# A change to a kernel

A Trainium2 kernel in raw Bass. Each change is traced through the code before it is run; then its result is given, and at the end why.

## The inputs

From the reference program:

~~~python
D_MODEL = 1024
BATCH = 1
SEQ = 256
DEPTH = 1
N_MEM = 256
EPS = 1e-6
HEAD_DIM = 64
DIL_PATTERNS = ((128, 1), (512, 4), (2048, 16))
N_GROUPS = len(DIL_PATTERNS)
ATTN_SLOTS = 4
ATTN_HEADS = N_GROUPS * ATTN_SLOTS
ATTN_WIDTH = ATTN_HEADS * HEAD_DIM
ATTN_OUT = ATTN_SLOTS * HEAD_DIM
ROT_DIM = HEAD_DIM // 4
ROPE_THETA = 500000.0
CONV_WIDTH = 768
CONV_K = 3
MEM_HEADS = 4
MEM_HEAD_DIM = 128
MEM_WIDTH = MEM_HEADS * MEM_HEAD_DIM
N_BRANCH = 3
IN_SIZES = (ATTN_WIDTH, ATTN_WIDTH, ATTN_WIDTH, CONV_WIDTH, CONV_WIDTH, CONV_WIDTH,
            MEM_WIDTH, N_BRANCH * D_MODEL)
IN_COLS = sum(IN_SIZES)
IN_SPLITS = tuple(int(c) for c in np.cumsum(IN_SIZES)[:-1])
N_EXPERT_GROUPS = 4
EXPERTS_PER_GROUP = 8
N_EXPERTS = N_EXPERT_GROUPS * EXPERTS_PER_GROUP
TOP_K = 2
EXPERT_FF = 512
MOE_BLOCK = 256
GRID_W = 64
CTX_LEN = 256
D_MIX = 2 * D_MODEL
SSD_WIDTH = D_MIX // 2
SSD_HEAD_DIM = 64
SSD_HEADS = SSD_WIDTH // SSD_HEAD_DIM
SSD_GROUPS = 2
SSD_STATE = 128
def setup_inputs(seed=0):
    out = dict(first_inputs(seed))
    for name, value in second_inputs(seed + 1).items():
        if name != "x":
            out[name + "_2"] = value
    return out
def setup_inputs(seed=0):
    import zlib
    import numpy as np
    out = dict(_drawn_inputs(seed))
    spreads = {}
    factors = {'g_mem': 8.0,
     'g_qn_attn': 6.019,
     'g_kn_attn': 4.198,
     'g_qn_mem': 8.0,
     'g_kn_mem': 4.044,
     'b_router_group': 23.408,
     'b_router_expert': 27.01,
     'ctx_2': 3.821,
     'c_ctx_2': 3.101,
     'b_ada_2': 3.05,
     'conv_b_ssd_2': 64.0,
     'd_skip_ssd_2': 64.0,
     'norm_w_ssd_2': 12.024,
     'norm_w_gdn_2': 2.727,
     'ln2_b_2': 2.856,
     'g_ffn': 3.724}
    for name, (base, spread) in spreads.items():
        noise = np.random.default_rng([zlib.crc32(name.encode()), seed]).standard_normal(out[name].shape)
        drawn = base * np.exp(spread * noise) if base else spread * noise
        out[name] = __import__('jax').numpy.asarray(drawn.astype(out[name].dtype))
    for name, factor in factors.items():
        out[name] = (out[name] * factor).astype(out[name].dtype)
    return out
~~~

## The kernel

This version passes the check below. Parts that the changes do not touch are left out, as marked.

~~~python
from contextlib import ExitStack
import concourse.bass as bass
import numpy as np
from concourse import mybir
F32 = mybir.dt.float32
I32 = mybir.dt.int32
ALU = mybir.AluOpType
ACT = mybir.ActivationFunctionType
AX = mybir.AxisListType
P = 128
D = 1024
KD = D // P
SEQ = 256
NT = SEQ // P
MAIN, FIVE, THREE, FOUR, TWO = (0, 1, 2, 3, 4, 5), (0, 1, 2, 3, 4), (5, 6, 7), (0, 1, 2, 3), (4, 5)
CTX_GAP = 3
STATE_FREE = ("rows", "gram", "rep", "cross", "expand")
SLOTS = 6
SLOT = 2048
LENT = {6: (28664, "ga12"), 7: (30712, "ga12"), 8: (2048, "ga20"), 9: (18048, "ga9")}
PAIRS = [(g, u) for u in range(SLOTS) for g in range(u)] + [(6, 7), (8, 9)]
WIDE = 512
EPS = 1e-6
LN_EPS = 1e-5
FAR = -1e30
HEADS, DH = 12, 64
DILATIONS = (1, 4, 16)
BAND = 64
ROT = DH // 8
CONV_TILES = 768 // P
MEM_HEADS, MEM_DH = 4, 128
GROUPS, PER_GROUP, FF = 4, 8, 512
EXPERTS = GROUPS * PER_GROUP
CAP = 32
QUADS = EXPERTS // 4
UNPLACED = 1000.0
FF_TILES = FF // P
THETA = 500000.0
ROUND = 1.5 * 2.0 ** 23
TURN = (6.28125, 0.001934051513671875, 2 * np.pi - 6.28125 - 0.001934051513671875)
GRID = 64
ROWS = SEQ // GRID
CHUNKS = 4
SSD_HEADS, SSD_P, SSD_G, SSD_N = 16, 64, 2, 128
GDN_HEADS, GDN_DH = 8, 128
TAPS = 5
FFN = 2816
FFN_TILES = FFN // P
ALPHA = 2.0 ** 0.25
CTX_PAD = SEQ + TAPS - 1
ROW_PAD = GRID + TAPS - 1
LAT_PAD = ROWS * ROW_PAD
COLS_A = {"g_mix": (0, 8), "g_mem": (8, 8), "g_ffn": (16, 8), "w_conv": (24, 18),
          "conv_b_ssd_2": (42, 12), "conv_w_ssd_2": (54, 60), "c_ctx_2": (114, 8)}
ROWS_A = 122
COLS_B = {"conv_w_gdn_2": (0, 120), "c_2": (120, 8)}
ROWS_B = 128
class TileOrder:
    def __init__(self):
        self.count = 0
        self.at = {}
        self.used = [0] * 8
        self.opened = {}
    def place(self, key, banks):
        assert key not in self.at, key
        turn = self.opened.get(banks, 0)
        self.opened[banks] = turn + 1
        bank = banks[turn % len(banks)]
        self.at[key] = (None, bank, self.used[bank])
        self.used[bank] += 1
        return self.at[key]
    def close(self, key):
        _, bank, turn = self.at[key]
        self.at[key] = (self.count, bank, turn)
        self.count += 1
def expert_phases():
    phases = [("start", 0.0)]
    for e in range(EXPERTS):
        phases += [(f"gate_up_a {e}", 1.8), (f"gate_up_b {e}", 1.8)]
        if e:
            phases.append((f"down {e - 1}", 1.9))
        phases.append((f"turn {e}", 0.3))
        if e % 4 == 1 and e // 4 + 1 < QUADS:
            phases.append((f"gather {e // 4 + 1}", 3.7))
        if e % 4 == 1 and e // 4:
            phases.append((f"scatter {e // 4 - 1}", 3.5))
    return phases + [("end", 5.0)]
# ... lines 88 to 94 stand in the diff
                order.append((phase, m + 1))
    return order
def context_phases():
    delta = {"rows": 2.4, "gram": 2.0, "rep": 3.6, "kS": 1.9, "M": 3.8, "u": 1.9, "M2": 1.9, "t": 1.9, "w": 1.9, "x": 1.9,
             "v": 1.9, "out": 1.9, "cross": 0.0, "expand": 0.0}
    phases = []
    for n in range(28):
        phases.append((f"channel{n}", 4.0 if CTX_GAP <= n < 26 else 0.5))
        if n == 1:
            phases.append(("decays", 1.0))
        if n == 3:
            phases.append(("cum", 0.5))
    phases.append(("squares", 1.0))
    phases += [(f"ssd{m}", 1.8) for m in range(4)]
    first = {"rows": 4.0, "gram": 4.0, "rep": 4.0, "kS": 10.0}
    return phases + [(f"{phase} {m}", first.get(phase, delta[phase]) if m == 0 else delta[phase])
                     for phase, m in delta_phases(range(4))]
def mixed_schedule():
    experts, context = expert_phases(), context_phases()
    total = sum(cost for _, cost in context)
    order, given, taken = [], 0.0, 0
    for i, (phase, _) in enumerate(experts):
        order.append(("expert", phase))
        while taken < len(context) and given + context[taken][1] / 2 <= total * (i + 1) / (len(experts) - 4):
            paired = context[taken][0] in [f"channel{n}" for n in range(CTX_GAP + 1, 26, 2)]
            for name, cost in context[taken:taken + 1 + paired]:
                order.append(("context", name))
                given += cost
            taken += 1 + paired
    return order + [("context", phase) for phase, _ in context[taken:]]
def weight_stream(schedule):
    before = ["in0", "in1", "in2", "in3", "in4", "in9", "mk0", "mk1"]
    before += [f"in{i}" for i in (5, 6, 7, 8, 10, 11, 12, 13, 14, 15)]
    before += ["ad0", "ad1", "ad2", "ad3", "pc0", "pc1", "pa", "pm", "wo0", "wo1"]
    mixed = ["cx0", "cx1"]
    for stream, phase in schedule:
        kind, _, i = phase.partition(" ")
        if kind.startswith("gate_up"):
            mixed += [f"g{kind[-1]}{i}", f"u{kind[-1]}{i}"]
        if kind == "down":
            mixed += [f"da{i}", f"db{i}"]
        if kind.startswith("channel") and CTX_GAP <= int(kind[7:]) < 26:
            name = f"cx{int(kind[7:]) // 2}"
            if name not in mixed:
                mixed.append(name)
    mixed += [f"da{EXPERTS - 1}", f"db{EXPERTS - 1}"]
    after = ["xb0", "xb1", "xb2", "k0", "k1", "v0", "v1", "q0", "q1", "gt0", "gt1", "z0", "z1"]
    after += [f"ad{i}" for i in range(4, 12)] + [f"w2{i}" for i in range(4)]
    after += [f"{w}{i}" for i in range(6) for w in ("fg", "fu")] + [f"fd{i}" for i in range(6)]
    return before, mixed, after
SCHEDULE = mixed_schedule()
def two_block_kernel(nc, a, out):
    before_experts, mixed_names, after_experts = weight_stream(SCHEDULE)
    ctx = ExitStack()
    with ctx:
        def sb(name, shape, dt=F32):
            return ctx.enter_context(nc.sbuf_tensor(name, shape, dt))
        def sem(name):
            return ctx.enter_context(nc.semaphore(name))
        ring_flat = sb("ring", [P, SLOTS * SLOT])
        ring = ring_flat[:, :].rearrange("p (s n) -> p s n", s=3)
        x = sb("x", [P, NT, D])
        const = sb("const", [P, 10, P])
        ident, ones, upto, since, below, above, blk16, off_below, off_above, slot_row = (const[:, i, :] for i in range(10))
        cols = sb("cols", [P, 2 * P])
        head_gain = sb("head_gain", [P, 2, DH])
        mem_gain = sb("mem_gain", [P, 2, MEM_DH])
        router_b = sb("router_b", [P, GROUPS + EXPERTS])
        router_w = sb("router_w", [P, KD, GROUPS + EXPERTS])
        gate_bias = sb("gate_bias", [P, 48])
        decay_rate = sb("decay_rate", [P, 48])
        d_skip = sb("d_skip", [P, SSD_HEADS])
        gdn_gain = sb("gdn_gain", [P, GDN_DH])
        stats = sb("stats", [P, 64])
# ... lines 169 to 202 left out
        S = at(28684, 3, 2, SEQ)
# ... lines 204 to 217 left out
        placeT = at(12288, QUADS, SEQ)
# ... lines 219 to 290 left out
        qT = at(20096, GDN_HEADS, SEQ)
# ... lines 292 to 294 left out
        k_junk = [at(30732, NT, GDN_HEADS, P), at(27616, NT, GDN_HEADS, P)]
        ssd_state = [at(16000 + 1024 * d, SSD_G, 512) for d in range(2)]
        gdn_state = [at(2048 + 1024 * d, GDN_HEADS, P) for d in range(2)]
# ... lines 298 to 305 left out
        def delta_buffers(wide, keys, triangle, MT_at, M2_at, U_at, T_at, K_at, QK_at, small_at):
            return {"spread": at(wide, 16, GDN_HEADS, 16), "rep": at(wide, 16, GDN_HEADS, 16), "XT": at(wide, GDN_HEADS, P),
                    "kT": at(keys, GDN_HEADS, P), "A": at(triangle, GDN_HEADS, P), "MT": at(MT_at, GDN_HEADS, P),
                    "M2T": at(M2_at, GDN_HEADS, P), "U": at(U_at, GDN_HEADS, P), "T": at(T_at, GDN_HEADS, P),
                    "M": at(K_at, GDN_HEADS, P), "k_rest": at(K_at, GDN_HEADS, P), "QK": [at(place, GDN_HEADS, P) for place in QK_at],
                    "rows": at(small_at, GDN_HEADS, 16), "Y": at(small_at + 128, 16, GDN_HEADS), "step": at(small_at + 256, 16, GDN_HEADS),
                    "pairs": at(small_at + 384, GDN_HEADS, 32)}
# ... lines 313 to 316 left out
        q_square = at(33152, GDN_HEADS, P)
# ... lines 318 to 329 left out
        filled = sem("filled")
# ... lines 331 to 338 left out
        def wait_drained(eng, key):
            _, bank, turn = order.at[key]
            eng.wait_ge(drained[bank], turn + 1)
# ... lines 342 to 358 left out
        def unit_source(name):
# ... lines 360 to 362 left out
            if kind in ("ga", "gb", "ua", "ub"):
                half = slice(4 * (kind[1] == "b"), 4 * (kind[1] == "b") + 4)
# ... lines 365 to 457 left out
        MOD_PHASES = ["cross 4", "expand 4", "kS 4", "v 4", "v 5", "v 6", "u 7", "w 7", "v 7"]
# ... lines 459 to 509 left out
        def row_group(d, q):
            return slice(4 * q, 4 * q + 4), (0, 4 * q)[d], (4 * q + 4, 16)[d]
        def gdn_pe(pe, steps, open_tile, transposes):
            for phase, m in delta_phases(steps):
                d, ci, c = STEPS[m]
                side, t = c // NT, c % NT
                tok, b, state = slice(t * P, (t + 1) * P), delta[side], gdn_state[d]
# ... lines 517 to 521 left out
                def of(name):
                    return lambda head: b[name][:, head, :]
                if phase == "rows":
                    pe.wait_ge(s["kn_ready"], c + 1)
                    for h in range(0 if m in SAME_KEYS else 2):
                        transposes(("gkT", m, h), [k_gdn[side][:, t, head * P:(head + 1) * P] for head in range(4 * h, 4 * h + 4)])
                    for h in range(2):
                        transposes(("gR", m, h), [cum[side][:, d, t, 16 + head:17 + head].to_broadcast([P, P])
                                                  for head in range(4 * h, 4 * h + 4)])
                if phase == "gram":
# ... lines 532 to 534 left out
                if phase == "cross":
                    for h in range(2 if side else 0):
                        eight("gQK", h, of("kT"), lambda head: qT[:, head, tok])
                if phase == "rep":
                    pe.wait_ge(s["spread_ready"], m + 1)
                    for q in range(4):
                        rows, lo, hi = row_group(d, q)
                        dst = open_tile(("gRep", m, q))[:, 0:32 * (hi - lo)]
                        nc.tensor.matmul(dst, blk16, b["spread"][:, rows, :, lo:hi], start=True, stop=True).then_inc(filled, 1)
                if phase == "kS" and ci:
                    for h in range(2):
                        wait_drained(pe, ("gS", m - 2, h))
                        eight("gK", h, of("kT"), lambda head: state[:, head, :])
                if phase == "M":
                    pe.wait_ge(s["XT_ready"], m + 1)
                    for h in range(2):
                        pe.wait_ge(s["off_ready"], 2 * m + h + 1)
                        eight("gM", h, of("XT"), of("A"))
                        eight("gMT", h, of("A"), of("XT"))
                if phase == "u":
                    for h in range(2):
                        if ci:
                            pe.wait_ge(s["r_ready"], 2 * (m - 2) + h + 1)
                            eight("gu", h, of("XT"), of("T"))
                        else:
                            pe.wait_ge(s["kv_ready"], 2 * m + h + 1)
                            eight("gu", h, of("XT"), of("U"))
                if phase == "M2":
                    for h in range(2):
                        wait_drained(pe, ("gM", m, h))
                        wait_drained(pe, ("gMT", m, h))
                        eight("gM2", h, of("M"), of("MT"))
# ... lines 567 to 575 left out
                if phase == "x":
# ... lines 577 to 579 left out
                    for h in range(2 if side else 0):
                        eight("go1", h, lambda head: qT[:, head, tok], lambda head: state[:, head, :])
# ... lines 582 to 585 left out
                if phase == "out":
                    for h in range(2):
                        wait_drained(pe, ("gv", m, h))
                        if side:
                            wait_drained(pe, ("gQK", m, h))
                            eight("go2", h, lambda head: b["QK"][m % 2][:, head, :], of("U"))
# ... lines 592 to 618 left out
        def second_block_pe(pe, open_tile, unit, used, transposes, product, tokens_by_weights, split_product):
# ... lines 620 to 648 left out
            for i, m in enumerate(LATENT):
                d, ci, c = STEPS[m]
                tok = slice((c - 2) * P, (c - 1) * P)
# ... lines 652 to 655 left out
                for q in range(4):
                    dst = open_tile(("ssd_rows", m, q))
                    for j in range(4):
                        last = nc.tensor.transpose(dst[:, j * P:(j + 1) * P],
                                                   cum[1][:, d, c - 2, 4 * q + j:4 * q + j + 1].to_broadcast([P, P]), ident)
# ... lines 661 to 668 left out
                if i == 3:
                    assert next(delta_steps) == "rows 4"
                    gate_tiles(GATES[6:7])
                    assert next(delta_steps) == "gram 4"
                    gate_tiles(GATES[7:8])
                    assert next(delta_steps) == "rep 4"
# ... lines 675 to 693 left out
            def mod_sum(tile):
# ... lines 695 to 697 left out
                nc.tensor.matmul(psum[:, 7, :], ad_pick[:, 0:1].to_broadcast([P, P]), ad_part, start=True, stop=True)\
                  .then_inc(s["mod_filled"], 1)
            def q_sums(t):
                pe.wait_ge(s["q_square_ready"], t + 1)
                dst = open_tile(("q_sums", t))
                for h in range(GDN_HEADS):
# ... lines 704 to 712 left out
            for phase in delta_steps:
# ... lines 714 to 719 left out
                if phase in ("M2 4", "M2 5"):
# ... lines 721 to 758 left out
            def hidden_tiles(kind, i, w, j, c, t, last_of):
                ch = slice(256 * j + c * P, 256 * j + (c + 1) * P)
                tok = slice(0, SEQ) if t is None else slice(t * P, (t + 1) * P)
# ... lines 762 to 841 left out
        def key_squares_act(eng, side):
# ... lines 843 to 845 left out
            for t in range(NT):
                for h in range(GDN_HEADS):
                    nc.scalar.activation(k_junk[side][:, t, h, :], k_gdn[side][:, t, h * P:(h + 1) * P],
                                         ACT.Square, accum_out=k_root[side][:, t, h:h + 1]).then_inc(s["k_sums"], 1)
        def gdn_act(eng, steps):
            for phase, m in delta_phases(steps):
# ... lines 852 to 871 left out
                if phase == "rep":
                    wait_filled(eng, ("gRep", m, 3))
                    for q in range(4):
                        rows, lo, hi = row_group(d, q)
                        part = wait_filled(eng, ("gRep", m, q))[:, 0:32 * (hi - lo)]
                        nc.scalar.copy(b["rep"][:, rows, :, lo:hi], part.rearrange("p (i h j) -> p i h j", i=4, h=GDN_HEADS))\
                          .then_inc(drain_of(("gRep", m, q)), 1)
                if phase == "kS" and ci:
                    for h in range(2):
# ... lines 881 to 883 left out
                        for i in range(4):
                            head = 4 * h + i
                            ins = nc.scalar.activation(b["T"][:, head, :], src[:, i * P:(i + 1) * P], ACT.Copy,
                                                       scale=beta_cum[side][:, d, t, head:head + 1])
                        ins.then_inc(drain_of(("gK", m, h)), 1)
                if phase == "M":
                    for h in range(2):
                        out4("gM", h, "M")
# ... lines 892 to 895 left out
                if phase == "M2":
# ... lines 897 to 981 left out
        def decays_dve(eng, side, step, link):
# ... lines 983 to 985 left out
            step(v.tensor_tensor(raw[side][:, :, 0:32], src[:, :, 0:32],
                                 gate_bias[:, 0:32].unsqueeze(1).to_broadcast([P, NT, 32]), ALU.add))
            v.tensor_tensor(raw[side][:, :, 32:48], src[:, :, 48:64],
                            gate_bias[:, 32:48].unsqueeze(1).to_broadcast([P, NT, 16]), ALU.add).then_inc(drain_of(("dta", side)), 1)
# ... lines 990 to 998 left out
            for first, n, place_at in ((0, 16, 0), (32, 8, 16)):
                for d in range(2):
                    part = slice(first + n * d, first + n * d + n)
                    v.tensor_tensor(log_a[side][:, :, d, place_at:place_at + n], soft[side][:, :, part],
                                    decay_rate[:, part].unsqueeze(1).to_broadcast([P, NT, n]), ALU.mult)\
# ... lines 1004 to 1031 left out
                src = pad[side][:, n % 3, tap_i:tap_i + width]
                if tap_i == 0:
                    link(v.tensor_scalar(dst, src, w, None, ALU.mult))
                elif tap_i < TAPS - 1:
                    link(v.scalar_tensor_tensor(dst, src, w, dst, ALU.mult, ALU.add))
                else:
                    v.scalar_tensor_tensor(dst, src, w, dst, ALU.mult, ALU.add).then_inc(s["conv_ready"], 1)
        def turned_dve(eng, side, n):
            if is_turned(side, n):
                key = ("turned", side, n)
                src = wait_filled(eng, key)[:, 0:SEQ].rearrange("p (t d) -> p t d", t=NT)
                nc.vector.tensor_copy(turned_out(side, n), src).then_inc(drain_of(key), 1)
        ssd_heads = lambda ap: ap.rearrange("p (h d) -> p h d", d=SSD_P)
        def ssd_state_dve(eng, m, link, spread):
            v = nc.vector
            d, ci, c = STEPS[m]
            side, t, state = c // NT, c % NT, ssd_state[STEPS[m][0]]
            for g in range(SSD_G):
                key = ("state", m, g)
                if ci:
                    link(v.tensor_tensor(ssd_heads(state[:, g, :]), ssd_heads(state[:, g, :]),
                                         spread(total[side][:, d, t, 8 * g:8 * g + 8], 8, SSD_P), ALU.mult))
                    src = wait_filled(eng, key)
                    v.tensor_tensor(state[:, g, :], src, state[:, g, :], ALU.add).then_inc(drain_of(key), 1)
                else:
                    v.tensor_copy(state[:, g, :], wait_filled(eng, key)).then_inc(drain_of(key), 1)
        gdn_heads = lambda ap: ap.rearrange("p (h d) -> p h d", d=GDN_DH)
        def gdn_dve(eng, steps, link, spread):
            v = nc.vector
            for phase, m in delta_phases(steps):
                d, ci, c = STEPS[m]
                side, t = c // NT, c % NT
                b = delta[side]
                halves = [(h, slice(4 * h, 4 * h + 4)) for h in range(2)]
                def four(key, h):
                    return wait_filled(eng, (key, m, h)).rearrange("p (h c) -> p h c", h=4)
                if phase == "rows":
                    for which, clip in (("A", ALU.max), ("QK", ALU.min))[:1 + side]:
                        dst = b["A"] if which == "A" else b["QK"][m % 2]
                        for h, heads in halves:
                            src = four("gR", h)
                            for i in range(4):
                                ins = v.tensor_scalar(dst[:, 4 * h + i, :], src[:, i, :],
                                                      cum[side][:, d, t, 16 + 4 * h + i:17 + 4 * h + i], 0.0, ALU.subtract, clip)
                            if which == "A" and side:
                                ins.then_inc(s["gdn_clipped"], 1)
                            else:
                                ins.then_inc(drain_of(("gR", m, h)), 1)
                if phase == "gram":
                    for h, heads in halves:
                        eng.wait_ge(s["gdn_decay"], 2 * m + h + 1)
                        src = four("gKK", h)
                        for i in range(4):
                            head = 4 * h + i
                            ins = v.scalar_tensor_tensor(b["A"][:, head, :], src[:, i, :], beta[side][:, t, 8 * d + head:8 * d + head + 1],
                                                         b["A"][:, head, :], ALU.mult, ALU.mult)
                        ins.then_inc(drain_of(("gKK", m, h)), 1)
                    for h, heads in halves:
                        wait_drained(eng, ("gKK", m, h))
                    for q in range(4):
                        part = slice(32 * q, 32 * q + 32)
                        ins = v.tensor_copy(b["pairs"][part, :, :], b["A"][part, :, part])
                    link(ins)
                    link(v.tensor_scalar(b["rows"], b["pairs"][:, :, 0:16], odd_16[:, 0:1], None, ALU.mult))
                    link(v.scalar_tensor_tensor(b["rows"], b["pairs"][:, :, 16:32], odd_16[:, 1:2], b["rows"], ALU.mult, ALU.add))
                    if m not in (0, 4):
                        wait_filled(eng, ("gu", m - 1, 1))
                    rows = b["rows"].rearrange("p h j -> p (h j)")
                    v.tensor_tensor(b["spread"].rearrange("p i h j -> p i (h j)"), rows.unsqueeze(1).to_broadcast([P, 16, P]),
                                    unit_16.unsqueeze(2).to_broadcast([P, 16, P]), ALU.mult).then_inc(s["spread_ready"], 1)
                if phase == "cross":
                    for h, heads in halves if side else ():
                        key, part = ("gQK", m, h), b["QK"][m % 2][:, heads, :]
                        eng.wait_ge(s["gdn_maskedT"], 2 * (m - 4) + h + 1)
# ... lines 1106 to 1115 stand in the diff
                        wait_drained(eng, ("gK", m, h))
                        eng.wait_ge(s["kv_ready"], 2 * m + h + 1)
                        v.tensor_tensor(b["T"][:, heads, :], b["U"][:, heads, :], b["T"][:, heads, :], ALU.subtract).then_inc(s["r_ready"], 1)
                for name, key, sign in (("w", "gw", ALU.add), ("x", "gx", ALU.add), ("v", "gv", ALU.subtract)):
                    for h, heads in halves if phase == name else ():
                        v.tensor_tensor(b["U"][:, heads, :], b["U"][:, heads, :], four(key, h), sign).then_inc(drain_of((key, m, h)), 1)
                if phase == "x" and side:
                    for h, heads in halves:
                        v.tensor_tensor(o_tmp[h], four("go1", h), spread(cum_exp[1][:, d, t, 16 + 4 * h:20 + 4 * h], 4, P), ALU.mult)\
                         .then_inc(drain_of(("go1", m, h)), 1)
                if phase == "out":
                    for h, heads in halves:
                        if side:
                            dst = gdn_heads(o_gdn[:, t, 512 * h:512 * h + 512])
                            wait_drained(eng, ("go1", m, h))
                            if m >= 6:
                                link(v.tensor_tensor(o_tmp[h], o_tmp[h], dst, ALU.add))
                            v.tensor_tensor(dst, four("go2", h), o_tmp[h], ALU.add).then_inc(drain_of(("go2", m, h)), 1)
                        if m == 0 and h == 0:
                            wait_returned(eng, 8)
                        if ci < 3:
                            state, src = gdn_state[d][:, heads, :], four("gS", h)
                            if ci == 0:
                                v.tensor_copy(state, src).then_inc(drain_of(("gS", m, h)), 1)
                            else:
                                link(v.tensor_tensor(state, state, spread(total[side][:, d, t, 16 + 4 * h:20 + 4 * h], 4, P), ALU.mult))
                                v.tensor_tensor(state, src, state, ALU.add).then_inc(drain_of(("gS", m, h)), 1)
                yield f"{phase} {m}"
        def context_dve(eng, step, link, root_ask, root_take, spread):
            v = nc.vector
            for n in range(len(CHANNELS[0]) + 2):
                if n < len(CHANNELS[0]):
                    convolve_dve(eng, 0, n, link)
                if n - 2 == 18:
                    wait_returned(eng, 9)
                turned_dve(eng, 0, n - 2)
                yield f"channel{n}"
                if n == 1:
                    decays_dve(eng, 0, step, link)
                    yield "decays"
                if n == 3:
                    cumulate_dve(eng, 0, step)
                    yield "cum"
            beta_cum_dve(eng, 0)
            yield "squares"
            for n in range(len(CHANNELS[0])):
                if CHANNELS[0][n][0] in ("xs", "bm"):
                    wait_drained(eng, ("turned", 0, n))
            def weighted_x(m):
                d, ci, c = STEPS[m]
                if m:
                    eng.wait_ge(s["x_rest_ready"], m)
                link(v.tensor_tensor(soft_rest, soft[0][:, c, 16 * d:16 * d + 16], rest[0][:, d, c, 0:16], ALU.mult))
                if m > 1:
                    wait_filled(eng, ("state", m - 2, 1))
                v.tensor_tensor(ssd_heads(x_rest[0][m % 2]), ssd_heads(xs[0][:, c, :]), spread(soft_rest, SSD_HEADS, SSD_P), ALU.mult)\
                 .then_inc(s["x_rest_ready"], 1)
            wait_returned(eng, 6, 7)
            weighted_x(0)
            for m in range(4):
                if m < 3:
                    weighted_x(m + 1)
                ssd_state_dve(eng, m, link, spread)
                if m == 0:
                    eng.wait_ge(s["k_sums"], NT * GDN_HEADS)
                    root_ask(k_root[0], 1.0)
                if m == 2:
                    root_take(k_root[0], "k_rooted")
                yield f"ssd{m}"
            eng.wait_ge(s["consts_ready"], 1)
            link(v.tensor_reduce(unit_16, ident.rearrange("p (g j) -> p j g", j=16), AX.X, ALU.add))
            for i in range(2):
                link(v.tensor_reduce(odd_16[:, i:i + 1], blk16.rearrange("p (b c) -> p c b", c=32)[:, 16 * i:16 * i + 1, :], AX.X, ALU.add))
# ... lines 1189 to 1197 stand in the diff
            for n in range(len(CHANNELS[1]) + 2):
                if n < len(CHANNELS[1]):
                    convolve_dve(eng, 1, n, link)
                turned_dve(eng, 1, n - 2)
                if n == 2:
                    decays_dve(eng, 1, step, link)
                if n == 7:
                    cumulate_dve(eng, 1, step)
            beta_cum_dve(eng, 1)
            eng.wait_ge(s["channels_ready"], len(CHANNELS[0]) + len(CHANNELS[1]))
            for n in range(12):
                if is_turned(1, n):
                    wait_drained(eng, ("turned", 1, n))
            for t in range(NT):
                step(v.tensor_tensor(ssd_heads(y_ssd[:, t, :]), ssd_heads(xs[1][:, t, :]), spread(d_skip[:, :], SSD_HEADS, SSD_P), ALU.mult))
            n = 0
            delta_steps = gdn_dve(eng, LATENT, link, spread)
            for i, m in enumerate(LATENT):
                d, ci, c = STEPS[m]
                t = c - 2
                if i == 0:
                    eng.wait_ge(s["k_sums"], 2 * NT * GDN_HEADS)
                    root_ask(k_root[1], 1.0)
                if i == 1:
                    root_take(k_root[1], "k_rooted")
                if i:
                    wait_filled(eng, ("y_inner", m - 1, 1))
                ins = v.tensor_tensor(ssd_heads(xdt), ssd_heads(xs[1][:, t, :]),
                                      spread(soft[1][:, t, 16 * d:16 * d + 16], SSD_HEADS, SSD_P), ALU.mult)
                ins.then_inc(s["xdt_ready"], 1)
                if ci < 3:
                    if i:
                        wait_filled(eng, ("state", m - 1, 1))
                    eng.wait_ge(s["xdt_ready"], i + 1)
                    v.tensor_tensor(ssd_heads(x_rest[1][0]), ssd_heads(xdt), spread(rest[1][:, d, t, 0:16], SSD_HEADS, SSD_P), ALU.mult)\
                     .then_inc(s["x_rest_ready"], 1)
                key = ("cb", m)
                order_of = (upto, since)[d].unsqueeze(1).to_broadcast([P, SSD_G, P])
                src = wait_filled(eng, key)[:, 0:2 * P].rearrange("p (g c) -> p g c", g=SSD_G)
                v.tensor_tensor(cb_mask, src, order_of, ALU.mult).then_inc(drain_of(key), 1)
                for q in range(4):
                    key = ("ssd_rows", m, q)
                    src = wait_filled(eng, key)
                    for j in range(4):
                        ins = v.tensor_scalar(att[:, q, j, :], src[:, j * P:(j + 1) * P],
                                              cum[1][:, d, t, 4 * q + j:4 * q + j + 1], 0.0, ALU.subtract, ALU.min)
                    ins.then_inc(drain_of(key), 1)
                for g in range(SSD_G):
                    key = ("y_state", m, g)
                    src = ssd_heads(wait_filled(eng, key))
                    v.tensor_tensor(ssd_heads(y_tmp), src, spread(cum_exp[1][:, d, t, 8 * g:8 * g + 8], 8, SSD_P), ALU.mult)\
                     .then_inc(drain_of(key), 1)
                    wait_drained(eng, key)
                    part = y_ssd[:, t, g * 512:(g + 1) * 512]
                    link(v.tensor_tensor(part, part, y_tmp, ALU.add))
                wait_drained(eng, ("cb", m))
                for q in range(4):
                    n += 1
                    eng.wait_ge(s["ssd_decay"], n)
                    v.tensor_tensor(att[:, q, :, :], att[:, q, :, :],
                                    cb_mask[:, q // 2, :].unsqueeze(1).to_broadcast([P, 4, P]), ALU.mult)\
                     .then_inc(s["att_ready"], 1)
                if i == 3:
                    assert next(delta_steps) == "rows 4"
                    assert next(delta_steps) == "gram 4"
                for g in range(SSD_G):
                    key = ("y_inner", m, g)
                    part = y_ssd[:, t, g * 512:(g + 1) * 512]
                    v.tensor_tensor(part, wait_filled(eng, key), part, ALU.add).then_inc(drain_of(key), 1)
                    wait_drained(eng, key)
                if ci < 3:
                    ssd_state_dve(eng, m, link, spread)
            def modulate(i):
                if i == MOD_FIRST:
# ... lines 1272 to 1282 left out
            def normed_y(t, g):
                eng.wait_ge(s["gain_in"], 16)
                part = slice(g * 512, (g + 1) * 512)
# ... lines 1286 to 1307 left out
            for phase in delta_steps:
                if phase in MOD_PHASES[2:]:
                    modulate(MOD_FIRST + MOD_PHASES.index(phase) - 1)
                if phase == "cross 4":
# ... lines 1312 to 1315 left out
                if phase == "M 4":
                    q_squares(0)
                if phase in ("M2 4", "M2 5"):
                    q_sums(int(phase[-1]) - 4)
                if phase == "M 5":
                    root_take(y_root)
                    q_squares(1)
                if phase == "M 6":
# ... lines 1324 to 1326 left out
                if phase == "M 7":
# ... lines 1328 to 1332 left out
                if phase in ("kS 6", "u 6", "M2 6", "v 6"):
                    n = ("kS 6", "u 6", "M2 6", "v 6").index(phase)
# ... lines 1335 to 1341 left out
            def residual(key, t, half, gate):
                part, tmp = slice(half * WIDE, (half + 1) * WIDE), ffn_tmp[:, half, :]
# ... lines 1344 to 1379 left out
        def normed_keys_pool(eng, g, side):
            eng.wait_ge(s["k_rooted"], side + 1)
            for t in range(NT):
                g.tensor_tensor(gdn_heads(k_gdn[side][:, t, :]), gdn_heads(k_gdn[side][:, t, :]),
                                k_root[side][:, t, :].unsqueeze(2).to_broadcast([P, GDN_HEADS, GDN_DH]), ALU.mult)\
# ... lines 1385 to 1390 left out
        def gdn_pool(eng, g, steps, link):
            for phase, m in delta_phases(steps):
# ... lines 1393 to 1395 left out
                halves = [(h, slice(4 * h, 4 * h + 4), slice(512 * h, 512 * h + 512)) for h in range(2)]
                by_head = lambda ap: ap.unsqueeze(2).to_broadcast([P, 4, P])
                by_row = lambda ap: ap.unsqueeze(1).to_broadcast([P, 4, P])
                if phase == "rows" and side:
                    for h, heads, dims in halves:
                        part = b["QK"][m % 2][:, heads, :]
                        eng.wait_ge(s["gdn_decayT"], 2 * (m - 4) + h + 1)
                        g.tensor_tensor(part, part, by_row((upto, since)[d]), ALU.mult).then_inc(s["gdn_maskedT"], 1)
                if phase == "kS":
                    for h, heads, dims in halves:
# ... lines 1406 to 1411 left out
                        g.tensor_tensor(b["U"][:, heads, :], gdn_heads(v_gdn[side][:, t, dims]),
                                        by_head(beta[side][:, t, 8 * d + 4 * h:8 * d + 4 * h + 4]), ALU.mult).then_inc(s["kv_ready"], 1)
                if phase == "M2" and ci < 3:
                    for h, heads, dims in halves:
                        wait_filled(eng, ("gM2", m, h))
                        g.tensor_tensor(b["k_rest"][:, heads, :], gdn_heads(k_gdn[side][:, t, dims]),
                                        by_head(rest[side][:, d, t, 16 + 4 * h:20 + 4 * h]), ALU.mult).then_inc(s["k_rest_ready"], 1)
                if phase == "rep":
                    eng.wait_ge(s["spread_ready"], m + 1)
                    for h, heads, dims in halves:
                        part = b["A"][:, heads, :]
                        g.tensor_tensor(part, part, by_row((off_below, off_above)[d]), ALU.mult).then_inc(s["off_ready"], 1)
                    rep, Y, tmp = b["rep"], b["Y"], b["step"]
                    link(g.tensor_copy(Y, unit_16.unsqueeze(2).to_broadcast([P, 16, GDN_HEADS])))
                    for q in range(4):
                        wait_drained(eng, ("gRep", m, q))
                    for j in (range(15), range(15, 0, -1))[d]:
                        left = (slice(j + 1, 16), slice(0, j))[d]
                        n = left.stop - left.start
                        link(g.tensor_tensor(tmp[:, 0:n, :], rep[:, left, :, j], Y[:, j:j + 1, :].to_broadcast([P, n, GDN_HEADS]), ALU.mult))
                        ins = g.tensor_tensor(Y[:, left, :], Y[:, left, :], tmp[:, 0:n, :], ALU.subtract)
                        if n > 1:
                            link(ins)
                    ins.then_inc(s["Y_ready"], 1)
# ... lines 1436 to 1453 left out
        def second_block_pool(eng, g, link):
# ... lines 1455 to 1473 left out
            for phase in delta_steps:
                if phase in ("u 5", "u 6"):
# ... lines 1476 to 1478 left out
                    g.tensor_tensor(gdn_heads(gate_silu[:, t, :]), gdn_heads(gate_silu[:, t, :]),
                                    gdn_gain[:, :].unsqueeze(1).to_broadcast([P, GDN_HEADS, GDN_DH]), ALU.mult)\
# ... lines 1481 to 1495 left out
            for t in range(NT):
                eng.wait_ge(s["h_ffn_ready"], t + 1)
                link(g.tensor_tensor(x[:, t, :], x[:, t, :], stats[:, 6 + t:7 + t].to_broadcast([P, D]), ALU.mult))
# ... lines 1499 to 1524 left out
        def rest_pe(pe):
# ... lines 1526 to 1539 left out
            with pe.Fori(0, EXPERTS) as i:
                for t in range(NT):
                    rows = slice(t * P, (t + 1) * P)
# ... lines 1543 to 1577 left out
        def rest_dve(eng):
            v = nc.vector
            for t in range(NT):
                for half in range(2):
                    wait_drained(eng, ("sc", QUADS - 1, t, half))
# ... lines 1583 to 1592 left out
        def experts_pe(pe, open_tile, unit, used, transposes):
# ... lines 1594 to 1602 left out
            def wide(e, part):
                q, rows = e // 4, slice(CAP * (e % 4), CAP * (e % 4) + CAP)
# ... lines 1605 to 1642 left out
            def scatter(q):
# ... lines 1644 to 1649 left out
                for t in range(NT):
                    for half in range(2):
                        dst = open_tile(("sc", q, t, half), THREE)
# ... lines 1653 to 1660 left out
            for e in range(EXPERTS):
# ... lines 1662 to 1669 left out
                if e % 4 == 1:
                    if e // 4 + 1 < QUADS:
# ... lines 1672 to 1677 left out
            scatter(QUADS - 1)
# ... lines 1679 to 1692 left out
        def experts_act(eng, copy_out):
            def y_out(e):
                q, rows = e // 4, slice(CAP * (e % 4), CAP * (e % 4) + CAP)
                if e % 4 == 0 and q >= 2:
                    wait_filled(eng, ("sc", q - 2, NT - 1, 1))
# ... lines 1698 to 1706 left out
            for e in range(EXPERTS):
# ... lines 1708 to 1721 left out
                if e % 4 == 1 and e // 4 + 1 < QUADS:
# ... lines 1723 to 1728 left out
        def experts_dve(eng):
            v = nc.vector
            def y_out(e):
                q, rows = e // 4, slice(CAP * (e % 4), CAP * (e % 4) + CAP)
                if e % 4 == 0 and q >= 2:
                    wait_filled(eng, ("sc", q - 2, NT - 1, 1))
# ... lines 1735 to 1738 left out
            def scatter_out(q):
                for t in range(NT):
                    for half in range(2):
                        key = ("sc", q, t, half)
                        if q:
                            wait_drained(eng, ("sc", q - 1, t, half))
# ... lines 1745 to 1748 left out
            for e in range(EXPERTS):
# ... lines 1750 to 1761 left out
                if e % 4 == 1:
                    if e // 4 + 1 < QUADS:
# ... lines 1764 to 1769 left out
            scatter_out(QUADS - 1)
            yield "end"
        @block.tensor
        def _(pe):
# ... lines 1774 to 1875 left out
            def scores(j):
# ... lines 1877 to 1886 left out
                for i in range(2):
                    if kind < 3:
                        head = 4 * kind + pair + 2 * i
                        part = slice(DH * (head % 2), DH * (head % 2) + DH)
                        q, k = qkT[part, head // 2, t * P:(t + 1) * P], qkT[part, 6 + head // 2, :]
# ... lines 1892 to 1898 left out
            def values(j):
# ... lines 1900 to 1910 left out
                for i in range(2):
                    head = (4 * kind if kind < 3 else 0) + pair + 2 * i
                    v = v_dil if kind < 3 else v_mem
                    last = product(dst[:, i * width:(i + 1) * width], lambda k: PT[:, j % 3, 2 * i + k, :],
                                   lambda k: v[:, k, head * width:(head + 1) * width], NT)
# ... lines 1916 to 1927 left out
            def modulation(i, which):
                wait_drained(pe, ("part", i))
                nc.tensor.matmul(open_tile(("ad", i, which)), ad_pick[:, which:which + 1].to_broadcast([P, P]), ad_parts[:, i, :],
# ... lines 1931 to 2121 left out
        def _(eng):
            steps, roots = [0], [0]
            v = nc.vector
            def step(ins):
                steps[0] += 1
                ins.then_inc(s["dve_step"], 1)
            def link(ins):
                step(ins)
# ... lines 2130 to 2133 left out
            def root_take(ss, signal=None):
                eng.wait_ge(s["root_done"], roots[0])
                ins = v.reciprocal(ss, ss)
                if signal:
                    ins.then_inc(s[signal], 1)
                else:
                    link(ins)
# ... lines 2141 to 2145 left out
            def spread(ap, *shape):
                return ap.unsqueeze(len(ap.shape)).to_broadcast([P, *shape])
# ... lines 2148 to 2183 left out
            for i in range(2):
                step(v.tensor_tensor(angle[:, i, :, :], spread(rope[:, 3, 0, :, 0], NT, ROT),
                                     inv_freq[:, :].unsqueeze(1).to_broadcast([P, NT, ROT]), ALU.mult))
# ... lines 2187 to 2201 left out
            for t in range(NT):
# ... lines 2203 to 2206 left out
                heads, ss = qk[:, t, :, :], head_root[:, t, 0:24]
                link(v.tensor_tensor(squares, heads, heads, ALU.mult))
                link(v.tensor_reduce(ss, squares, AX.X, ALU.add))
                root_mean(ss, DH)
                link(v.tensor_tensor(heads, heads, spread(ss, 24, DH), ALU.mult))
                for i in range(2):
                    step(v.tensor_tensor(heads[:, 12 * i:12 * i + 12, :], heads[:, 12 * i:12 * i + 12, :],
                                         head_gain[:, i, :].unsqueeze(1).to_broadcast([P, 12, DH]), ALU.mult))
                eng.wait_ge(s["dve_step"], steps[0])
                x1, x2 = heads[:, :, 0:ROT], heads[:, :, ROT:2 * ROT]
                tmp = squares[:, :, 0:4 * ROT].rearrange("p h (f r) -> p f h r", f=4)
                c = cos[:, t, :].unsqueeze(1).to_broadcast([P, 24, ROT])
                sn = sin[:, t, :].unsqueeze(1).to_broadcast([P, 24, ROT])
# ... lines 2220 to 2225 left out
            for t in range(NT):
# ... lines 2227 to 2229 left out
                heads, ss = qk_mem[:, t, :, :], head_root[:, t, 0:8]
                sq = squares.rearrange("p h d -> p (h d)")[:, 0:1024].rearrange("p (h d) -> p h d", h=8)
                link(v.tensor_tensor(sq, heads, heads, ALU.mult))
                link(v.tensor_reduce(ss, sq, AX.X, ALU.add))
                root_mean(ss, MEM_DH)
                link(v.tensor_tensor(heads, heads, spread(ss, 8, MEM_DH), ALU.mult))
                step(v.tensor_tensor(heads[:, 0:4, :], heads[:, 0:4, :],
                                     mem_gain[:, 0, :].unsqueeze(1).to_broadcast([P, 4, MEM_DH]), ALU.mult))
                eng.wait_ge(s["dve_step"], steps[0])
                v.tensor_tensor(heads[:, 4:8, :], heads[:, 4:8, :],
                                mem_gain[:, 1, :].unsqueeze(1).to_broadcast([P, 4, MEM_DH]), ALU.mult).then_inc(s["qk_ready"], 1)
            def logits(j):
# ... lines 2242 to 2246 left out
                if kind < 3:
                    rows = mask[:, t if kind == 0 else kind + 1, :]
                    v.scalar_tensor_tensor(buf, src, DH ** -0.5, rows.unsqueeze(1).to_broadcast([P, 2, SEQ]),
# ... lines 2250 to 2294 left out
            for t in range(NT):
# ... lines 2296 to 2299 left out
                v.tensor_tensor(e, low.unsqueeze(1).to_broadcast([P, 3, 4]), m, ALU.subtract).then_inc(s["peaks_ready"], 1)
# ... lines 2301 to 2306 left out
                link(v.tensor_tensor(e, e, total.unsqueeze(1).to_broadcast([P, 3, 4]), ALU.mult))
# ... lines 2308 to 2361 left out
            v.tensor_tensor(r_log, src[:, 0:72].rearrange("p (t c) -> p t c", t=NT),
                            router_b[:, :].unsqueeze(1).to_broadcast([P, NT, 36]), ALU.add).then_inc(drain_of("router"), 1)
# ... lines 2364 to 2367 left out
            def first_of(values, top, out, n, signal=None):
                prio = r_prio[:, 8 - n:8].unsqueeze(1).to_broadcast([P, NT, n])
# ... lines 2370 to 2372 left out
                ins = v.tensor_tensor(out, out, spread(r_col[:, 1, :], NT, n), ALU.is_equal)
                if signal:
                    ins.then_inc(s[signal], 1)
                else:
                    link(ins)
# ... lines 2378 to 2392 left out
            hots, by_group = r_tmp[:, 5, :, :], lambda row: row.unsqueeze(1).to_broadcast([P, GROUPS, 8])
# ... lines 2394 to 2413 left out
            for t in range(NT):
                v.tensor_tensor(by_slot(place[:, t, :]), slot_row[:, 0:CAP].unsqueeze(1).to_broadcast([P, EXPERTS, CAP]),
# ... lines 2416 to 2429 left out
        def _(eng):
            g, steps = nc.gpsimd, [0]
            def link(ins):
                steps[0] += 1
                ins.then_inc(s["pool_step"], 1)
# ... lines 2435 to 2446 left out
            wide = blk16.rearrange("p (b c) -> p b c", c=16)
            keep_where(wide, [[-16, P // 16], [0, 16]], 0, 1, ALU.is_ge, 0.0)
            keep_where(wide, [[16, P // 16], [0, 16]], 15, -1, ALU.is_ge, 0.0)
            for off, order_of in ((off_below, below), (off_above, above)):
                link(g.tensor_tensor(off, order_of, blk16, ALU.mult))
# ... lines 2452 to 2518 left out
~~~

## The check

Each version is built for the chip and then run in the instruction-level simulator with its race detector on. The run must end, and the outputs must be finite and agree with the reference within bounds. A version can fail by a data race, a semaphore race, a deadlock, NaN or inf, wrong values, a read of memory that it has not written, or a refusal by the build. The simulator fills memory that was never written with NaN and refuses most reads of bytes that still belong to an earlier tile. The race detector takes semaphore waits and drains, with what follows from them, as order. Queue order serves between TensorE's matmuls and transposes, except in the row-tile case below; on another engine it does not order a compute instruction's write after an earlier compute instruction's read, whatever the distance. It also counts as data races, when nothing orders them, two engines on one PSUM bank and 32-partition quadrant, reads included; two matmuls from different row tiles of one tiling mode into one bank and quadrant; and two Pool instructions in which different Q7 cores both read or both write the same 16 partitions, the cores being counted from each operand's start partition. A wait on an engine's compute instruction covers its earlier compute instructions. Most reads of SBUF or PSUM bytes last written under another tensor's name are refused, padding included.

## Change 1, to the kernel above

~~~diff
--- before.py
+++ after.py
@@ -88,7 +88,7 @@
 def delta_phases(steps):
     order = [(phase, steps[0]) for phase in STATE_FREE]
     for m in steps:
-        for phase in ("kS", "M", "rows", "u", "M2", "gram", "t", "w", "rep", "x", "v", "cross", "out", "expand"):
+        for phase in ("kS", "M", "rows", "u", "gram", "M2", "t", "rep", "w", "x", "v", "cross", "out", "expand"):
             if phase not in STATE_FREE:
                 order.append((phase, m))
             elif m + 1 in steps:
@@ -1106,10 +1106,11 @@
                         v.tensor_tensor(part, four("gQK", h), part, ALU.mult).then_inc(drain_of(key), 1)
                 if phase == "expand":
                     eng.wait_ge(s["Y_ready"], m + 1)
-                    for head in range(GDN_HEADS):
-                        ins = v.tensor_tensor(b["XT"][:, head, :].rearrange("p (g j) -> p g j", j=16),
-                                              b["Y"][:, :, head].unsqueeze(1).to_broadcast([P, 8, 16]),
-                                              blk16.rearrange("p (g j) -> p g j", j=16), ALU.mult)
+                    for h in range(2):
+                        heads = slice(4 * h, 4 * h + 4)
+                        ins = v.tensor_tensor(b["XT"][:, heads, :].rearrange("p h (g j) -> p h g j", j=16),
+                                              b["Y"][:, :, heads].rearrange("p j h -> p h j").unsqueeze(2).to_broadcast([P, 4, 8, 16]),
+                                              blk16.rearrange("p (g j) -> p g j", j=16).unsqueeze(1).to_broadcast([P, 4, 8, 16]), ALU.mult)
                     ins.then_inc(s["XT_ready"], 1)
                 if phase == "kS" and ci:
                     for h, heads in halves:
@@ -1189,9 +1190,6 @@
             yield from gdn_dve(eng, range(4), link, spread)
         def second_block_dve(eng, step, link, root_mean, root_ask, root_take, square_sums, spread):
             v = nc.vector
-            for t in range(NT):
-                for half in range(2):
-                    wait_drained(eng, ("sc", QUADS - 1, t, half))
             for t in range(NT):
                 link(v.tensor_tensor(h_lat[:, t, :], x[:, t, :], mod_a[:, 1, :], ALU.mult))
                 v.tensor_tensor(h_lat[:, t, :], h_lat[:, t, :], mod_a[:, 0, :], ALU.add).then_inc(s["hlat_ready"], 1)
~~~

### Trace

1. The diff, hunk by hunk.
   - Hunk 1: in `delta_phases`, `gram m+1` moves from after `M2 m` to before it, and `rep m+1` from after `w m` to before it. It touches PSUM tiles gKK, gM2, gRep and gw, buffers A, pairs, rows, spread, rep and Y, and semaphores `spread_ready`, `off_ready` and `Y_ready`.
   - Hunk 2: DVE `expand` becomes two multiplies of four heads in place of eight of one head. It touches XT, Y, blk16 and `XT_ready`.
   - Hunk 3: `second_block_dve` loses four `wait_drained(eng, ("sc", QUADS - 1, t, half))` in front of the reads of `x`.

2. Run of the new order for steps 0..3.
   - It opens with rows 0, gram 0, rep 0, cross 0, expand 0.
   - m=0 gives kS 0, M 0, rows 1, u 0, gram 1, M2 0, t 0, rep 1, w 0, x 0, v 0, cross 1, out 0, expand 1.
   - m=3 has no successor: kS 3, M 3, u 3, M2 3, t 3, w 3, x 3, v 3, out 3.
   - Every phase appears as often as before. The asserts on "rows 4", "gram 4" and "rep 4" concern the opening list, which is unchanged. Each `MOD_PHASES` name still occurs, in the same relative order.

3. Does `mixed_schedule` change the weight stream? The channel phases precede the delta phases, and the moved costs are the same numbers. `weight_stream` looks only at gate_up, down and channel phases, and every engine follows one `SCHEDULE`. Nothing moves in the ring.

4. Can `spread` of gram 1 overwrite XT of step 0 too early? XT is read by PE in M 0 (gM, gMT) and u 0 (gu). DVE executes `wait_filled(eng, ("gu", m - 1, 1))`, that is gu 0 half 1, before writing spread. TensorE completes matmuls in program order, so M 0 is covered as well. For m=3 the wait is on gu 2; for m=4 the guard is skipped, as no earlier latent step exists. The XT overlay is closed by that line.

5. The wide area deserves a size check. `spread` and `rep` are 16*8*16 = 2048 elements, XT is 8*128 = 1024. The upper 1024 could be lent to another matrix. If that were MT, read by gM2 0, gram 1 would now precede that read. The addresses passed to `delta_buffers` are left out, so no overlap is shown. The explicit guard names gu, the last reader of XT, and no M2 tile.

6. A, pairs and rows. A of step 1 is already written in rows 1, before M2 0 in both orders, so A is not newly early. Pool's `off_ready` multiply waits on `spread_ready`, which follows DVE's reads of A. DVE's pairs and rows are rewritten once per step, with waits on gKK filled and drained in between.

7. Y and rep. Pool rewrites Y in rep 1 after `spread_ready` >= 2. DVE issued expand 0, the last reader of Y 0, before that increment, and a wait on an engine's compute instruction covers its earlier compute instructions. ACT writes rep only after gRep 3 is filled, so all four reads of spread are over. No read is overtaken.

8. Can the bank order form a cycle?
   - Gram 1 needs gKK 1 from PE, `gdn_decay` and gu 0; on PE the tiles and on ACT the rows work come earlier. DVE drains gKK before any wait on gM2.
   - Rep 1 opens four gRep tiles, while ACT waits for gRep 3 before draining any. At least four banks are therefore in use already. Tiles in front are now gT 0 in place of gw 0. The drain of gT is left out, but its phase precedes rep on each engine.
   - PE w 0 then waits for gRep drains from ACT, which depend only on PE rep. DVE has no rep phase to block it. No cycle appears.

9. k_rest overlays M. Pool writes k_rest in M2 m only after gM2 half h is filled; gram and rep of m+1 never read M. Counts such as 2*m+h+1 stay monotonic in m, since no phase passes the same phase of another step.

10. Hunk 2, values. The output is [P,4,8,16], with steps 128, 16, 1. Y[:, :, heads] is [P,16,4], turned to [P,4,16] with steps 1 and 8, then [P,4,8,16] with step 0 over g. blk16 has steps 0, 16, 1. Element (h,g,j) = Y[j, head] * blk16[16g+j], the old formula. For h=1, heads are 4..7, the last head being 7.

11. Hunk 2, legality and order. The Trainium skill's page "DVE: scalar operands, raw-bit mode, write accounting and state across instructions" gives tensor-tensor three 3-D patterns. The partition count is separate, and each operand has three free dimensions, so they fit. `XT_ready` sits on the second multiply and remains one increment per m; PE's wait covers the first multiply too. Both SBUF inputs start at partition 0.

12. Hunk 3: do other waits cover x? Scatter drains for quad 7 are increments on DVE's own writes of `x`, and the h_lat multiply reads `x[:, t, :]`. The page "VectorE: DVE Perf Modes" of the Trainium skill says DRAIN does not make a same-engine read after write safe, so some wait is required. By step 3's schedule, the context phases finish about four expert phases before the end, so no context work certainly separates them.

13. `rest_dve` opens with the identical loop over t and half, waiting for `("sc", QUADS - 1, t, half)`, at the function's own level. Overflow work must be added to `x` before h_lat reads it, so its place is between the experts and the second block. If the call is unconditional, all four waits remain and the removed ones were duplicates. The call site is left out; if it stands inside a branch, the branch not taken would leave the read unordered. The printed function has its waits ahead of any loop, which speaks for duplicates, though not conclusively.

14. Weighing. The reorder is guarded by the gu wait and by counted semaphores, and the wide multiply computes the same values within operand limits. The riskiest access is the h_lat read of `x`, closed by the loop at the head of `rest_dve` if that is always executed. A data race there is the main alternative, followed by a hidden overlay of the wide area. The forecast is a pass with moderate confidence.

Verdict before the run: it passes the check (chance of passing: 60 in 100).

### Result

The version failed with a data race.

~~~text
RaceCondition: Single-core race (core 0)
READ(x) without proper synchronization with prior op WRITE(x) which is DVE instruction #742, but this READ is only synchronized with DVE instructions through #741.
Prior Instruction I-10016 : DVE TensorTensor wait:S[filled]>=471 out=[dt.float32@x_set+512:[[2048, 128], [1, 512]]] in=[dt.float32@psum_set+3072:[[4096, 128], [1, 512]], dt.float32@x_set+512:[[2048, 128], [1, 512]]] op=AluOpType.add  update:S[drained6]++1
Current Instruction I-10079 : DVE TensorTensor out=[dt.float32@area_set+20096:[[35760, 128], [1, 1024]]] in=[dt.float32@x_set:[[2048, 128], [1, 1024]], dt.float32@area_set+1024:[[35760, 128], [1, 1024]]] op=AluOpType.mult  update:S[dve_step]++1
~~~

## Trying a fix

Step 14 names the unordered read: DVE #742 is likely scatter 7, t=0, half=1, adding into `x_set+512`; the `h_lat` multiply reads all 1024 columns while ordered only through #741. Deleting the four waits caused this. `rest_dve`, likely conditional, cannot replace them, so they return before `h_lat`, covering t=1 as well.

~~~diff
--- before.py
+++ after.py
@@ -1192,4 +1192,7 @@
             v = nc.vector
             for t in range(NT):
+                for half in range(2):
+                    wait_drained(eng, ("sc", QUADS - 1, t, half))
+            for t in range(NT):
                 link(v.tensor_tensor(h_lat[:, t, :], x[:, t, :], mod_a[:, 1, :], ALU.mult))
                 v.tensor_tensor(h_lat[:, t, :], h_lat[:, t, :], mod_a[:, 0, :], ALU.add).then_inc(s["hlat_ready"], 1)
~~~

The waits order both halves of both `x` tiles before either `h_lat` multiply, on every path. They use increments that the scatter already makes, so no count or space changes. The reordered phases and the wide `expand` stay. The remaining risk is a fault later in the second block: `gram` no longer follows `M2` on PE, so an overlay in a left-out address could now race. That keeps the chance below certainty. Chance of passing: 84 in 100.

The patched version passed the check.

The pass confirms that the four restored waits close the race; the patched version was not run on a chip. The patch cures the fault and gives up hunk 3 whole, while the new phase order and the wide `expand` stay. The first multiply again waits for the t=1 adds too, as before the change. The patched version is the kernel before the change with hunks 1 and 2 alone, so its pass is a run of those two. The restored waits name only the scatter's adds of the last quad; whether left-out lines of `rest_dve` add to `x` afterwards, and what would order those adds, is not shown, so "on every path" above holds for the scatter's adds alone. That `rest_dve` is conditional remains a guess at left-out lines.

## Why change 1 failed

The deciding rule is the one given under the check: the race detector takes semaphore waits and drains, with what follows from them, as order, so for it queue order on VectorE does not make a same-engine read after write safe. Before the change, the loop at the head of `second_block_dve` supplied that order. Without it, bank reuse likely covered one add alone: with `THREE = (5, 6, 7)` the fourth tile reuses the first tile's bank, so its fill follows that add's drain.

On a chip, harm is unlikely. That page measured that one intervening DVE op removes the staleness, and by the loop order the two t=1 adds likely stand between. That was not run on a chip, and it is a measurement, not a guarantee.

The trace in hindsight. Step 13 went wrong. Step 12 had correctly found that some wait is required between the scatter adds and the multiply. Step 13 then leaned towards duplicates, which holds only if `rest_dve` always runs before `second_block_dve`; it named the branch as a risk, and the forecast still took the call as unconditional.

Printed code spoke against that. `rest_pe` repeats work in `pe.Fori(0, EXPERTS)`, and `CAP = 32` suggests a bound on the tokens placed per expert, so "rest" reads as an overflow path that an ordinary input need not take. The kernel before the change also held the same loop at the head of both functions, which fits two alternative routes to `x`. That the waits stand ahead of any loop inside `rest_dve` says nothing about a branch around its call.

Step 12 also left undone the bank arithmetic: four tiles over three banks likely order only the first add ahead of the last fill. Steps 4, 10 and 11 hold for the lines they read, and the patched version keeps both of those edits.

To carry over. When a change removes waits on an engine's own writes because another function holds the same waits, establish that this function runs on every path to the read. Otherwise count which writes the remaining fills and drains cover, bank by bank.
